# A change to a kernel

A Trainium2 kernel in Tile. Each change is traced through the code before it is run; then its result is given, and at the end why.

## The inputs

From the reference program:

~~~python
D_MODEL = 1024
BATCH = 1
SEQ = 512
DEPTH = 1
CHUNK = 64
D_MIX = D_MODEL
D_RNN = D_MIX // 2
RNN_BLOCKS = 8
RNN_BLOCK = D_RNN // RNN_BLOCKS
CONV_WIDTH = 4
RG_C = 8.0
N_HEADS = 8
HEAD_DIM = 64
D_ATTN = N_HEADS * HEAD_DIM
IDX_HEADS = 8
IDX_DIM = 64
TOPK_KEYS_MAX = 256
Q_BLOCK = 128
N_EXPERTS = 32
TOPK_EXPERTS = 4
D_FF = D_MODEL
SWIGLU_ALPHA = 1.702
SWIGLU_LIMIT = 7.0
MOE_BLOCK = 256
EPS = 1e-6
IN_SPLITS = [D_RNN, D_RNN, D_ATTN, D_ATTN, D_ATTN, IDX_HEADS * IDX_DIM, IDX_DIM, IDX_HEADS]
D_IN = sum(IN_SPLITS)
kernel_name = "hybrid_rglru_dsa_moe_adaln"
_drawn_inputs = setup_inputs
def setup_inputs(seed: int = 0) -> dict:
    key = jax.random.key(seed)
    ks = jax.random.split(key, 26)
    f32 = jnp.float32
    L = DEPTH
    def nrm(k, shape, scale):
        return jax.random.normal(k, shape, f32) * scale
    a_c = jax.random.uniform(ks[12], (L, D_RNN), f32, 0.81, 0.998)
    sig = a_c ** (1.0 / RG_C)
    return {
        "x": nrm(ks[0], (BATCH, SEQ, D_MODEL), 1.0),
        "c": nrm(ks[1], (BATCH, D_MODEL), 1.0),
        "w_ada": nrm(ks[2], (L, D_MODEL, 6 * D_MODEL), 0.5 * D_MODEL ** -0.5),
        "b_ada": nrm(ks[3], (L, 6 * D_MODEL), 0.02),
        "norm1_g": 1.0 + nrm(ks[4], (L, D_MODEL), 0.02),
        "w_in": nrm(ks[5], (L, D_MODEL, D_IN), D_MODEL ** -0.5),
        "conv_w": nrm(ks[6], (L, CONV_WIDTH, D_RNN), CONV_WIDTH ** -0.5),
        "conv_b": nrm(ks[7], (L, D_RNN), 0.02),
        "w_rg_a": nrm(ks[8], (L, RNN_BLOCKS, RNN_BLOCK, RNN_BLOCK), RNN_BLOCK ** -0.5),
        "b_rg_a": nrm(ks[9], (L, D_RNN), 0.02),
        "w_rg_x": nrm(ks[10], (L, RNN_BLOCKS, RNN_BLOCK, RNN_BLOCK), RNN_BLOCK ** -0.5),
        "b_rg_x": nrm(ks[11], (L, D_RNN), 0.02),
        "lru_lambda": jnp.log(sig) - jnp.log1p(-sig),
        "q_norm_g": 1.0 + nrm(ks[13], (L, HEAD_DIM), 0.02),
        "k_norm_g": 1.0 + nrm(ks[14], (L, HEAD_DIM), 0.02),
        "kidx_norm_g": 1.0 + nrm(ks[15], (L, IDX_DIM), 0.02),
        "rg_out_g": 1.0 + nrm(ks[16], (L, D_RNN), 0.02),
        "attn_out_g": 1.0 + nrm(ks[17], (L, D_ATTN), 0.02),
        "w_out": nrm(ks[18], (L, D_MIX, D_MODEL), D_MIX ** -0.5),
        "norm2_g": 1.0 + nrm(ks[19], (L, D_MODEL), 0.02),
        "w_router": nrm(ks[20], (L, D_MODEL, N_EXPERTS), D_MODEL ** -0.5),
        "b_router": nrm(ks[21], (L, N_EXPERTS), 0.01),
        "w1": nrm(ks[22], (L, N_EXPERTS, D_MODEL, 2 * D_FF), D_MODEL ** -0.5),
        "b1": nrm(ks[23], (L, N_EXPERTS, 2 * D_FF), 0.02),
        "w2": nrm(ks[24], (L, N_EXPERTS, D_FF, D_MODEL), D_FF ** -0.5),
        "b2": nrm(ks[25], (L, N_EXPERTS, D_MODEL), 0.02),
    }
def setup_inputs(seed=0):
    import zlib
    import numpy as np
    out = dict(_drawn_inputs(seed))
    spreads = {}
    factors = {'norm1_g': 3.487,
     'conv_b': 3.69,
     'b_rg_a': 8.0,
     'b_rg_x': 8.0,
     'q_norm_g': 8.0,
     'k_norm_g': 8.0,
     'kidx_norm_g': 4.812,
     'rg_out_g': 8.0,
     'attn_out_g': 8.0,
     'norm2_g': 3.954,
     'b_router': 7.618,
     'b1': 8.0,
     'b2': 43.744}
    for name, (base, spread) in spreads.items():
        noise = np.random.default_rng([zlib.crc32(name.encode()), seed]).standard_normal(out[name].shape)
        drawn = base * np.exp(spread * noise) if base else spread * noise
        out[name] = __import__('jax').numpy.asarray(drawn.astype(out[name].dtype))
    for name, factor in factors.items():
        out[name] = (out[name] * factor).astype(out[name].dtype)
    return out
~~~

## The kernel

This version passes the check below. Parts that the changes do not touch are left out, as marked.

~~~python
from contextlib import ExitStack
from functools import partial
import concourse.bass as bass
import concourse.tile as tile
from concourse import mybir
from concourse._compat import with_exitstack
F32 = mybir.dt.float32
F32R = mybir.dt.float32r
BF = mybir.dt.bfloat16
I32 = mybir.dt.int32
AF = mybir.ActivationFunctionType
OP = mybir.AluOpType
AX = mybir.AxisListType
PSUM = bass.MemoryType.PSUM
DRAM = bass.MemoryType.DRAM
S, D, H, HD, E, FF = 512, 1024, 8, 64, 32, 1024
NT = S // 128
KD = D // 128
EPS = 1e-6
NEG = -1.0e30
GONE = -3.0e38
LIMIT = 7.0
GLU_MAX = 6.9999532
CAP = 128
ARENA = 191
SLOT = 16
MAGIC = float(0x5F1FFFF9)
def at(ap, off, dims):
    return bass.AP(tensor=ap.tensor, offset=ap.offset + off, ap=dims)
@with_exitstack
def layer(ctx, tc, x, c, w_ada, b_ada, norm1_g, w_in, conv_w, conv_b, w_rg_a, b_rg_a, w_rg_x, b_rg_x,
# ... lines 32 to 34 left out
    V, A, T, G = nc.vector, nc.scalar, nc.tensor, nc.gpsimd
    dbg = dbg or {}
    def dump(name, t):
        if name in dbg:
            nc.gpsimd.dma_start(dbg[name], t)
    const = ctx.enter_context(tc.tile_pool(name="const", bufs=1))
    dram = ctx.enter_context(tc.tile_pool(name="dram", bufs=1, space=DRAM))
    psp = ctx.enter_context(tc.tile_pool(name="psp", bufs=1, space=PSUM))
    base = (nc.sbuf_usable_end - ARENA * 1024) // 1024 * 1024
    views = {}
    h2_d = dram.tile([S, D], F32, name="h2_d")
    mod_d = dram.tile([4, D], F32, name="mod_d")
    out_rows = out[0]
    bk = [psp.tile([128, 512], F32, name=f"bank{i}") for i in range(8)]
    turn = {}
    def bank(*which):
        n = turn[which] = turn.get(which, -1) + 1
        return bk[which[n % len(which)]]
    def mem(kb, *shape, dt=F32):
        n = 1
        for d in shape:
            n *= d
        key = (kb, n, dt)
        if key not in views:
            assert kb * 1024 % 32 == 0 and kb * 1024 + n * (2 if dt == BF else 4) <= nc.sbuf_usable_end - base
            views[key] = nc.alloc_sbuf_tensor_at(f"mem{len(views)}", [128, n], dt, offset=base + int(kb * 1024)).ap()
        v = views[key]
        if len(shape) > 1:
            names = "abcd"[:len(shape)]
            v = v.rearrange(f"p ({' '.join(names)}) -> p {' '.join(names)}", **dict(zip(names, shape)))
        return v
    def pair(kb, blocks, n, per, src):
        step = per * n / 256
        raw = [mem(kb + step * j, per, n) for j in range(blocks // per)]
        for j, t in enumerate(raw):
            src(t, slice(j * per, j * per + per))
        return raw, [mem(kb + step * j, per, n, dt=F32R) for j in range(blocks // per)]
    R = [SLOT * i for i in range(7)]
    hh, hl = mem(R[5], KD, S, dt=F32R), mem(R[6], KD, S, dt=F32R)
    qiT = mem(R[3], H, S, dt=F32R)
    zq, zk = mem(R[3], NT, 512), mem(R[3] + 8, NT, 512)
    yR, yB = mem(R[4], 4, S), mem(R[4] + 8, NT, 512)
    zv = mem(112, NT, 512)
    kiwi = mem(120, NT, HD + H)
    whi_at = (121.125, 131.375)
    wrt, cs32 = mem(139.375, KD, E), mem(140.375, KD, 32)
    xn = mem(141.625, NT, D)
    xr_gx = mem(141.625, 8, S + 3)
    xrp, gx = xr_gx[:, 0:4, :], xr_gx[:, 4:8, 0:S]
    kih, kil = mem(157.75, S, dt=F32R), mem(159.75, S, dt=F32R)
    kds = mem(161.75, S)
    rls = [mem(165.75 + 2 * j, S) for j in range(2)]
    masks = mem(169.75, 1280)
    mask = [masks[:, 64 * i * (i + 1):64 * (i + 1) * (i + 2)] for i in range(NT)]
    kh = mem(141.625, H, S, dt=F32R)
    kl = mem(161.75, 4, S, dt=F32R)
    qT = mem(174.75, H, S, dt=F32R)
    Ps = [mem(121.125 + 2 * j, S) for j in range(4)]
    PTs = [mem(129.125 + 2 * j, 4, 128) for j in range(4)]
    part = mem(R[6], NT, D)
    g1r = mem(157.75, D)
    A2r, sh2r = [mem(140.5 + 4 * j, D) for j in range(2)]
    sqB = mem(137.125, 512)
    jp = mem(187, 128, dt=I32)
    G.iota(jp, pattern=[[1, 128]], base=0, channel_multiplier=-1)
    ident = const.tile([128, 128], F32)
    V.tensor_scalar(ident, jp, 0.0, None, op0=OP.is_equal)
    later = const.tile([128, 128], BF)
    V.tensor_scalar(later, jp, 0.0, None, op0=OP.is_gt)
    onesb = const.tile([128, 128], BF)
    V.memset(onesb, 1.0)
    ones = const.tile([128, 32], F32)
    V.memset(ones, 1.0)
    slots = const.tile([128, 128], BF)
    G.iota(slots, pattern=[[1, 128]], base=0, channel_multiplier=0, allow_small_or_imprecise_dtypes=True)
    tok = const.tile([128, NT], F32)
    G.iota(tok, pattern=[[128, NT]], base=0, channel_multiplier=1, allow_small_or_imprecise_dtypes=True)
    fold = const.tile([128, E], F32)
    V.tensor_add(fold, ident[:, 0:32], ident[:, 32:64])
    V.tensor_add(fold, fold, ident[:, 64:96])
    V.tensor_add(fold, fold, ident[:, 96:128])
    def rstd_of(ss, n, name, t=None):
        if t is None:
            t = const.tile([128, 3, ss.shape[-1]], F32, name=name, tag=name, bufs=2)
        v, y, q = t[:, 0], t[:, 1], t[:, 2]
        V.tensor_scalar(v, ss, 1.0 / n, EPS, op0=OP.mult, op1=OP.add)
        yi = y.bitcast(I32)
        V.tensor_scalar(yi, v.bitcast(I32), 1, None, op0=OP.logical_shift_right)
        V.tensor_scalar(yi, yi, -1.0, MAGIC, op0=OP.mult, op1=OP.add)
        for a, b in ((0.703952253, 0.703952253 * 2.38924456), (0.5, 1.5), (0.5, 1.5)):
            V.scalar_tensor_tensor(q, y, -a, v, op0=OP.mult, op1=OP.mult)
            V.tensor_mul(q, q, y)
            V.scalar_tensor_tensor(y, q, b, y, op0=OP.add, op1=OP.mult)
        return y
    def hilo(hi, lo, src, sub=None):
        A.copy(hi, src)
        (sub or V).tensor_sub(lo, src, hi)
    def mm3(p, ah, al, bh, bl, k, n):
        T.matmul(p, ah, bh, start=(k == 0), stop=False)
        T.matmul(p, al, bh, start=False, stop=False)
        T.matmul(p, ah, bl, start=False, stop=(k == n - 1))
    for i in range(NT):
        nc.sync.dma_start(xn[:, i], x[0, i * 128:(i + 1) * 128, :])
    cc = const.tile([128, KD], F32)
# ... lines 139 to 142 left out
    def load_ada(v, k, n):
        t = ada[2 * (1 - v) + k // 4]
        nc.sync.dma_start(t[:, k % 4:k % 4 + n], wa_v[:, k:k + n, v * D:(v + 1) * D])
# ... lines 146 to 159 left out
    def load_vki(t, ks):
        nc.sync.dma_start(t[:, :, 0:256], wi_v[:, ks, 2304:2560])
        nc.sync.dma_start(t[:, :, 256:328], wi_v[:, ks, 3072:3144])
    def load_in(kb, c0, n=512):
        return pair(kb, KD, n, 2, lambda t, ks: nc.sync.dma_start(t, wi_v[:, ks, c0:c0 + n]))
    def part_of(t, a, b):
        return [v[:, :, a:b] for v in t[0]], [v[:, :, a:b] for v in t[1]]
    ss = const.tile([128, NT], F32)
    for i in range(NT):
        A.activation(mem(R[0] + 4 * i, D), xn[:, i, :], AF.Square, accum_out=ss[:, i:i + 1])
    for k in range(4, 8):
        load_ada(0, k, 1)
    w_vki = pair(R[2], KD, 328, 2, load_vki)
    w_qi = load_in(R[0], 2560)
    w_xr = load_in(R[1], 0)
    rs1 = rstd_of(ss, D, "rs1")
    for i in range(NT):
        V.tensor_scalar(xn[:, i, :], xn[:, i, :], rs1[:, i:i + 1], None, op0=OP.mult)
    xT = [mem(112 + 2 * k, S) for k in range(4)] + [mem(131.375 + 2 * k, S) for k in range(4)]
    for k in range(KD):
        p = bank(2, 3)
        for i in range(NT):
            T.transpose(p[:, i * 128:(i + 1) * 128], xn[:, i, k * 128:(k + 1) * 128], ident)
        (A.copy if k % 2 else V.tensor_copy)(xT[k], p)
    svt = const.tile([128, 67], F32)
    p0 = bank(7)
    T.transpose(p0[:, :67], sv, ident[:67, :67])
    V.tensor_copy(svt, p0[:, :67])
    bcols = svt[:, 43:67].rearrange("p (v k) -> p v k", v=3)
    cs = const.tile([128, KD], F32)
    A.activation(cs, cc, AF.Tanh, scale=0.5)
    V.scalar_tensor_tensor(cs, cs, 1.0, cc, op0=OP.add, op1=OP.mult)
    V.tensor_scalar(cs32, cs[:, :, None].to_broadcast([128, KD, 32]), 0.5, None, op0=OP.mult)
    pa = bank(6)
    for v in range(2):
# ... lines 195 to 201 left out
    for j in range(4):
        T.transpose(pt[:, j, :], ada1[:, j * 128:(j + 1) * 128], ident)
    A1 = const.tile([128, KD], F32)
    B1 = const.tile([128, KD], F32)
    for o, b, m in ((A1, 0, 0), (B1, 1, 64)):
        V.tensor_add(o.rearrange("p (g j) -> p g j", g=2), pt[:, :, m:m + 64:32].rearrange("p j g -> p g j"),
                     bcols[:, b, :].rearrange("p (g j) -> p g j", g=2))
    V.scalar_tensor_tensor(A1, A1, 1.0, bcols[:, 2, :], op0=OP.add, op1=OP.mult)
    for k in range(KD):
        h = mem(176.75 + 2 * (k % 4), S)
        (G if k % 2 else V).tensor_scalar(h, xT[k], A1[:, k:k + 1], B1[:, k:k + 1], op0=OP.mult, op1=OP.add)
        A.activation(hh[:, k, :], xT[k], AF.Identity, scale=A1[:, k:k + 1], bias=B1[:, k:k + 1])
        V.tensor_sub(hl[:, k, :], h, hh[:, k, :])
    V.tensor_scalar(svt[:, 20:28], svt[:, 20:28], 0.5, None, op0=OP.mult)
# ... lines 216 to 219 left out
    grg = lambda b: svt[:, 32 + b:33 + b]
    gat = lambda b: svt[:, 36 + b:37 + b]
    gq, gk, gki = svt[:, 40:41], svt[:, 41:42], svt[:, 42:43]
    coef = const.tile([128, 4], F32)
    A.activation(coef, svt[:, 28:32], AF.Exp, scale=-1.0)
    A.activation(coef, coef, AF.Ln, bias=1.0)
    V.tensor_scalar(coef, coef, -4.0, None, op0=OP.mult)
    npiece = [0]
    def split_in(raw, low, sub=None):
        npiece[0] += 1
        hi = mem(whi_at[(npiece[0] + 1) % 2], KD, raw[0].shape[2], dt=F32R)
        for q in range(4):
            hilo(hi[:, 2 * q:2 * q + 2], low[q], raw[q], sub)
        return hi, lambda k: low[k // 2][:, k % 2]
    def tok_piece(t, evac, sub=None):
        n = t[0][0].shape[2]
        hi, lo = split_in(*t, sub)
        for i in range(NT):
            p = bank(0, 1)
            sl = slice(i * 128, (i + 1) * 128)
            for k in range(KD):
                mm3(p[:, :n], hh[:, k, sl], hl[:, k, sl], hi[:, k, :], lo(k), k, KD)
            evac(i, p)
    def ch_piece(t, evac, b0, sub=None):
        hi, lo = split_in(*t, sub)
        for b in range(2):
            p = bank(0, 1)
            sl = slice(b * 128, (b + 1) * 128)
            for k in range(KD):
                mm3(p, hi[:, k, sl], lo(k)[:, sl], hh[:, k, :], hl[:, k, :], k, KD)
            evac(b0 + b, p)
    def halves(piece, t, evac, sub=None):
        for a in range(2):
            piece(part_of(t, 256 * a, 256 * a + 256), *evac(a), sub)
    def ev_vki(i, p):
        A.copy(zv[:, i, 256:512], p[:, 0:256])
        A.copy(kiwi[:, i, :], p[:, 256:328])
    def ev_tok(z, c0):
        return lambda i, p: A.copy(z[:, i, c0:c0 + 256], p[:, :256])
    def ev_qi(b, p):
        a, o = 2 * b, 2 * b + 1
        A.copy(qiT[0:64, a, :], p[0:64])
        V.tensor_sub(qiT[64:128, a, :], p[0:64], qiT[0:64, a, :])
        A.copy(qiT[64:128, o, :], p[64:128])
        V.tensor_sub(qiT[0:64, o, :], p[64:128], qiT[64:128, o, :])
    def ev_xr(b, p):
        A.copy(xrp[:, b, 3:], p)
    def ev_xg(b, p):
        A.copy(gx[:, b, :], p)
    hi, lo = split_in(*w_vki)
    ps = [bk[j] for j in (0, 1, 4, 5)]
# ... lines 271 to 282 left out
    ssk = const.tile([128, NT], F32)
# ... lines 284 to 291 left out
    A.activation(kih, p, AF.Copy, scale=gki)
    V.scalar_tensor_tensor(kil, p, gki, kih, op0=OP.mult, op1=OP.subtract)
    wis = const.tile([128, NT, H], F32)
    V.tensor_scalar(wis, kiwi[:, :, HD:], float(8 ** -0.5), None, op0=OP.mult)
    rl_n = [0]
    def scores(i):
        n = 128 * (i + 1)
        sc = mask[i]
        for h in range(H):
            p = bank(2, 3)
            q = qiT[:, h, i * 128:(i + 1) * 128]
            T.matmul(p[:, :n], q, kih[:, :n], start=True, stop=False)
            T.matmul(p[:, :n], q, kil[:, :n], start=False, stop=True)
            rl_n[0] += 1
            rl = rls[rl_n[0] % 2]
            A.activation(rl[:, :n], p[:, :n], AF.Relu, scale=float(HD ** -0.5))
            if h == 0:
                V.tensor_scalar(sc[:, :n], rl[:, :n], wis[:, i, 0:1], None, op0=OP.mult)
            else:
                V.scalar_tensor_tensor(sc[:, :n], rl[:, :n], wis[:, i, h:h + 1], sc[:, :n], op0=OP.mult, op1=OP.add)
        V.memset(sc[0:64, n - 64:n], NEG)
    m8s = [[const.tile([128, 8], F32, name=f"m8{i}{j}") for j in range(2)] for i in range(1, NT)]
    def select(i, r):
        sc, m8 = mask[i], m8s[i - 1][r % 2]
        V.max(m8, sc)
        V.match_replace(sc, m8, sc, GONE)
        if r == 15:
            V.tensor_scalar(sc, sc, 0.5 * GONE, NEG, op0=OP.is_gt, op1=OP.mult)
    V.memset(mask[0], 0.0)
    V.memset(mask[0][0:64, 64:128], NEG)
    bd = mem(R[4] + 8, 2, 4, 128)
    def load_bd():
        G.memset(bd, 0.0)
        for g, w in enumerate((w_rg_a, w_rg_x)):
            for s in range(2):
                nc.sync.dma_start(bd[s * 64:(s + 1) * 64, g, :, s * 64:(s + 1) * 64],
                                    w[0, s::2].rearrange("b i j -> i b j"))
    rg_u, rg_m = mem(174.75, 4, S), mem(182.75, 4, S)
    def rg_in(b):
        u, m, a = rg_u[:, b], rg_m[:, b], xrp[:, b, 3:]
        A.activation(u, xrp[:, b, 0:S], AF.Identity, scale=cw(0, b), bias=cb(b))
        for j in range(1, 4):
            V.scalar_tensor_tensor(u, xrp[:, b, j:j + S], cw(j, b), u, op0=OP.mult, op1=OP.add)
        pr, pi = bank(4, 5), bank(4, 5)
        T.matmul(pr, bd[:, 0, b, :], u, start=True, stop=True)
        T.matmul(pi, bd[:, 1, b, :], u, start=True, stop=True)
        A.activation(m, pr, AF.Tanh, scale=0.5, bias=bra(b))
        A.activation(pi, pi, AF.Tanh, scale=0.5, bias=brx(b))
        V.scalar_tensor_tensor(u, pi, 1.0, u, op0=OP.add, op1=OP.mult)
        A.activation(a, m, AF.Exp, scale=coef[:, b:b + 1], bias=coef[:, b:b + 1])
        A.activation(m, m, AF.Tanh, scale=coef[:, b:b + 1], bias=coef[:, b:b + 1])
        A.activation(pr, a, AF.Square)
        V.scalar_tensor_tensor(m, pr, 1.0, m, op0=OP.add, op1=OP.mult)
    def rg_out():
        A.activation(rg_m, rg_m, AF.Sqrt, scale=-0.25)
        A.activation(gx, gx, AF.Gelu_apprx_tanh)
        for b in range(4):
            G.tensor_mul(rg_u[:, b], rg_u[:, b], rg_m[:, b])
            V.tensor_tensor_scan(yR[:, b], xrp[:, b, 3:], rg_u[:, b], 0.0, OP.mult, OP.add)
            G.tensor_mul(yR[:, b], gx[:, b], yR[:, b])
    nld = [0]
    ats = (174.75, 182.75), (R[3], R[3] + 8, 157.75)
    def modulate(st):
# ... lines 355 to 369 left out
        if st == 0:
            V.scalar_tensor_tensor(rowf[64:128, :], rowf[64:128, :], 1.0, n2row[64:128, :], op0=OP.add, op1=OP.mult)
        nc.sync.dma_start(mod_d[2 * st:2 * st + 2, :].rearrange("v (h n) -> (v h) n", h=2), rowf[0:128:32, :])
    for i in range(1, NT):
# ... lines 374 to 387 left out
    brt = const.tile([128, E], F32)
    nc.scalar.dma_start(brt, at(b_router, 0, [[0, 128], [1, E]]))
    nc.scalar.dma_start(wrt, w_router[0].rearrange("(p k) e -> p k e", k=KD))
    b1t = const.tile([96, 2 * FF], BF)
# ... lines 392 to 394 left out
    b1o = b1f[0:96].rearrange("p (f two) -> p f two", two=2)[:, :, 1]
    G.tensor_scalar(b1o, b1o, 1.0, None, op0=OP.add)
    G.tensor_copy(b1t, b1f[0:96])
    for j in range(1, 3):
        for q in range(j, 3):
            c = slice(32 * q, 32 * q + 32)
            G.tensor_sub(b1f[c], b1f[c], b1t[c])
            G.tensor_copy(b1t[c], b1f[c])
    w_v = load_in(R[1], 2048, 256)
    dump("gx", gx)
    dump("xr", xrp)
    dump("yR", yR)
    def norm_heads(z, name, kb, tmp):
        sa = const.tile([128, NT * H], F32, name="sa" + name)
        for i in range(NT):
            sq = tmp[i % 2].rearrange("p (h d) -> p h d", h=H)
            A.activation(sq, z[:, i].rearrange("p (h d) -> p h d", h=H), AF.Square)
            V.reduce_sum(sa[:, i * H:(i + 1) * H], sq, axis=AX.X)
        return rstd_of(sa, HD, name, mem(kb, 3, NT * H)).rearrange("p (i h) -> p i h", i=NT)
    def prep_k(pr, r):
        k2 = mem(R[4] + 8 + 4 * (pr % 2), NT, 2, 2, HD)
        for i in range(NT):
            z = zk[:, i, pr * 128:(pr + 1) * 128].rearrange("p (h d) -> p h d", h=2)
            V.tensor_mul(k2[:, i], z[:, :, None, :].to_broadcast([128, 2, 2, HD]),
                         r[:, i, 2 * pr:2 * pr + 2, None, None].to_broadcast([128, 2, 2, HD]))
        for s in range(2):
            a = slice(64 * s, 64 * s + 64)
            p = bank(4, 5)
            for i in range(NT):
                T.transpose(p[:, i * 128:(i + 1) * 128], k2[:, i, s].rearrange("p a d -> p (a d)"), ident)
            A.activation(kh[:, 2 * pr + s, :], p, AF.Copy, scale=gk)
            V.scalar_tensor_tensor(kl[a, pr, :], p[a], gk[a], kh[a, 2 * pr + s, :], op0=OP.mult, op1=OP.subtract)
    def prep_q(pr):
        p = bank(4, 5)
        for i in range(NT):
            T.transpose(p[:, i * 128:(i + 1) * 128], zq[:, i, pr * 128:(pr + 1) * 128], ident)
        for s in range(2):
            a, b = slice(64 * s, 64 * s + 64), slice(64 - 64 * s, 128 - 64 * s)
            h = 2 * pr + s
            A.activation(qT[a, h, :], p[a], AF.Copy, scale=gq[a])
            V.scalar_tensor_tensor(qT[b, h, :], p[a], gq[a], qT[a, h, :], op0=OP.mult, op1=OP.subtract)
    def rows_of(t, v):
        nc.sync.dma_start(t, at(mod_d, v * D, [[0, 128], [1, D]]))
    def split_out(a, kb, g):
        raw, low = wo[a]
        hi = mem(kb, 4, D, dt=F32R)
        for b in range(4):
            G.tensor_mul(raw[b][:, 0], raw[b][:, 0], g1r)
            A.activation(hi[:, b], raw[b][:, 0], AF.Copy, scale=g(b))
            V.scalar_tensor_tensor(low[b][:, 0], raw[b][:, 0], g(b), hi[:, b], op0=OP.mult, op1=OP.subtract)
        return hi, [v[:, 0] for v in low]
    ssA = const.tile([128, NT], F32)
    mh, ml = mem(R[3] + 8, 4, S, dt=F32R), mem(R[4], 4, S, dt=F32R)
    def rg_half():
        p = bank(7)
        sq = mem(R[4] + 8, 4, S)
        for b in range(4):
            A.activation(sq[:, b], yR[:, b], AF.Square)
            T.matmul(p[32 * b:32 * b + 32, :], ones, sq[:, b], start=True, stop=True)
        V.tensor_copy(sq[:, 0], p)
        p = bank(7)
        for i in range(NT):
            T.matmul(p[:, i:i + 1], sq[:, 0, i * 128:(i + 1) * 128], fold[:, 0:1], start=True, stop=True)
        V.tensor_copy(ssA, p[:, 0:NT])
        r = rstd_of(ssA, 512, "rs1")
        for b in range(4):
            hilo(mh[:, b], ml[:, b], yR[:, b])
        wh, wl = split_out(0, R[1], grg)
        return r, wh, wl
    def rg_out_tile(i, r, wh, wl):
        for n in range(2):
            p = bank(0, 1)
            ns = slice(n * 512, (n + 1) * 512)
            for b in range(4):
                sl = slice(i * 128, (i + 1) * 128)
                mm3(p, mh[:, b, sl], ml[:, b, sl], wh[:, b, ns], wl[b][:, ns], b, 4)
            V.scalar_tensor_tensor(part[:, i, ns], p, r[:, i:i + 1], part[:, i, ns], op0=OP.mult, op1=OP.add)
    halves(tok_piece, w_k, lambda a: (ev_tok(zk, 256 * a),), G)
    rk = norm_heads(zk, "k", 191, rls)
    tok_piece(w_v, ev_tok(zv, 0))
    for pr in range(4):
        prep_k(pr, rk)
    w_q = load_in(R[2], 1024)
    wo_v = w_out[0].rearrange("(b p) n -> p b n", p=128)
    wo = [None, None]
    def load_wo(a):
        wo[a] = pair(R[2 * a], 4, D, 1, lambda t, bs: nc.sync.dma_start(t, wo_v[:, 4 * a + bs.start:4 * a + bs.stop]))
    load_wo(0)
    rows_of(g1r, 0)
    half_a = rg_half()
    halves(tok_piece, w_q, lambda a: (ev_tok(zq, 256 * a),))
    for i in range(NT):
        nc.sync.dma_start(part[:, i], x[0, i * 128:(i + 1) * 128, :])
    load_wo(1)
    rq = norm_heads(zq, "q", 191.5, [mem(174.75 + 2 * j, S) for j in range(2)])
    for i in range(NT):
        z = zq[:, i].rearrange("p (h d) -> p h d", h=H)
        (G if i % 2 else V).tensor_mul(z, z, rq[:, i, :, None].to_broadcast([128, H, HD]))
    for pr in range(4):
        prep_q(pr)
    natt = [0]
    def attend(i):
        n = 128 * (i + 1)
        ts = slice(i * 128, (i + 1) * 128)
        po = bank(6)
        sums = const.tile([128, 2, H], F32, name="sums", tag="sums", bufs=2)
        for h in range(H):
            pr, s = h // 2, h % 2
            a = slice(64 * s, 64 * s + 64)
            p = bank(2, 3)
            T.matmul(p[:, :n], qT[:, h, ts], kh[:, h, :n], start=True, stop=False)
            T.matmul(p[:, :n], qT[a, h, ts], kl[a, pr, :n], start=False, stop=True)
            natt[0] += 1
            P, PT = Ps[natt[0] % 4], PTs[natt[0] % 4]
            low = const.tile([128, 1], F32, name="low", tag="low", bufs=4)
            V.tensor_tensor_reduce(P[:, :n], p[:, :n], mask[i], -float(HD ** -0.5), 3.0e38, OP.add, OP.min, low)
            A.activation(P[:, :n], P[:, :n], AF.Exp, scale=-1.0, bias=low, accum_out=sums[:, 0, h:h + 1])
            pp = bank(4, 5)
            for j in range(i + 1):
                T.transpose(pp[:, j * 128:(j + 1) * 128], P[:, j * 128:(j + 1) * 128], ident)
            (A.copy if h % 2 else V.tensor_copy)(PT[:, 0:i + 1, :], pp[:, :n].rearrange("p (j q) -> p j q", j=i + 1))
            for j in range(i + 1):
                T.matmul(po[:, h * HD:(h + 1) * HD], PT[:, j, :], zv[:, j, h * HD:(h + 1) * HD],
                         start=(j == 0), stop=(j == i))
        V.reciprocal(sums[:, 1], sums[:, 0])
        V.tensor_mul(yB[:, i].rearrange("p (h d) -> p h d", h=H), po.rearrange("p (h d) -> p h d", h=H),
                     sums[:, 1, :, None].to_broadcast([128, H, HD]))
    selb = const.tile([128, NT, E], BF)
    gts = const.tile([128, NT, E], F32)
    c0 = const.tile([128, E], F32)
    def router_weights():
        cols = const.tile([128, 2, KD], F32, name="cols2")
        for j in range(2):
            nc.sync.dma_start(cols[:, j, :], at(mod_d, (1 + j) * D, [[KD, 128], [1, KD]]))
        p = bank(7)
        for k in range(KD):
            T.matmul(p[:, :E], cols[:, 1, k:k + 1].to_broadcast([128, 128]), wrt[:, k, :], start=(k == 0), stop=(k == KD - 1))
        V.tensor_add(c0, p[:, :E], brt)
        V.tensor_mul(wrt, wrt, cols[:, 0, :, None].to_broadcast([128, KD, E]))
    def mix_tile(i, wh, wl):
        y = yB[:, i]
        ssB = const.tile([128, 1], F32, name="ssB", tag="ssB", bufs=2)
        A.activation(sqB, y, AF.Square, accum_out=ssB)
        r = rstd_of(ssB, 512, "rB")
        bh, bl = [mem(R[4] + 4 * (i % 2) + 2 * j, 4, 128, dt=F32R) for j in range(2)]
        p = bank(4, 5).rearrange("p (b t) -> p b t", b=4)
        for b in range(4):
            T.transpose(p[:, b], y[:, b * 128:(b + 1) * 128], ident)
        hilo(bh, bl, p)
        o = part[:, i]
        for n in range(2):
            p = bank(0, 1)
            ns = slice(n * 512, (n + 1) * 512)
            for b in range(4):
                mm3(p, bh[:, b], bl[:, b], wh[:, b, ns], wl[b][:, ns], b, 4)
            V.scalar_tensor_tensor(o[:, ns], p, r, o[:, ns], op0=OP.mult, op1=OP.add)
    def router_tile(i):
        o = part[:, i]
        x2T = mem(112 + 4 * (i % 2), KD, 128)
        h2 = mem(172 + 4 * (i % 2), D)
        for q in range(2):
            p = bank(4, 5)
            for k in range(4):
                T.transpose(p[:, k * 128:(k + 1) * 128], o[:, 4 * q + k::KD], ident)
            A.copy(x2T[:, 4 * q:4 * q + 4, :], p.rearrange("p (k t) -> p k t", k=4))
        ss2 = const.tile([128, 1], F32, name="ss2", tag="ss2", bufs=2)
        A.activation(h2, o, AF.Square, accum_out=ss2)
        p = bank(7)
        for k in range(KD):
            T.matmul(p[:, :E], x2T[:, k, :], wrt[:, k, :], start=(k == 0), stop=(k == KD - 1))
        r = rstd_of(ss2, D, "r2")
        lg = const.tile([128, E], F32, name="lgr", tag="lgr", bufs=2)
        V.scalar_tensor_tensor(lg, p[:, :E], r, c0, op0=OP.mult, op1=OP.add)
        if "logits" in dbg:
            nc.gpsimd.dma_start(dbg["logits"][i * 128:(i + 1) * 128, :], lg)
        m8 = const.tile([128, 12], F32, name="m8r", tag="m8r", bufs=2)
        V.max(m8[:, 0:8], lg)
        V.tensor_scalar(m8[:, 8:12], m8[:, 0:4], -1.0, None, op0=OP.mult)
        V.memset(m8[:, 4:8], 3.0e38)
        mr = const.tile([128, E], F32, name="mr", tag="mr", bufs=2)
        V.match_replace(mr, m8[:, 0:8], lg, GONE)
        V.tensor_scalar(selb[:, i, :], mr, 0.5 * GONE, None, op0=OP.is_lt)
        st = const.tile([128, 6], F32, name="str", tag="str", bufs=2)
        A.activation(st[:, 2:6], m8[:, 0:4], AF.Exp, bias=m8[:, 8:9], accum_out=st[:, 0:1])
        A.activation(lg, lg, AF.Exp, bias=m8[:, 8:9])
        for q in range(2):
            ns = slice(q * 512, (q + 1) * 512)
            V.scalar_tensor_tensor(h2[:, ns], o[:, ns], r, A2r[:, ns], op0=OP.mult, op1=OP.mult)
            (V if q else G).tensor_add(h2[:, ns], h2[:, ns], sh2r[:, ns])
        nc.sync.dma_start(h2_d[i * 128:(i + 1) * 128, :], h2)
        V.reciprocal(st[:, 1:2], st[:, 0:1])
        V.scalar_tensor_tensor(gts[:, i, :], lg, st[:, 1:2], selb[:, i, :], op0=OP.mult, op1=OP.mult)
    for r in range(16):
        for i in (2, 3):
            select(i, r)
    upto_me = mem(191.5, 128, dt=BF)
    V.tensor_sub(upto_me, onesb, later)
    for i in (3, 2, 1, 0):
        attend(i)
    router_weights()
    for i in range(NT):
        rg_out_tile(i, *half_a)
    for t, v in ((A2r, 1), (sh2r, 2)):
        rows_of(t, v)
    half_b = split_out(1, R[5], gat)
    for i in (3, 2, 1):
        mix_tile(i, *half_b)
    router_tile(3)
    mix_tile(0, *half_b)
    for i in (2, 1, 0):
        router_tile(i)
    BT = 32
    BLOCKS = [3, 3] + [4] * 6 + [3] * 10 + [2] * 12 + [1] * 2
    ranks = {n: [r for r in range(2, E) if BLOCKS[r] == n] for n in (1, 2, 3, 4)}
    ORDER = [0, 1] + [ranks[n].pop(0) for n in [4, 2, 3, 2, 3] * 5 + [4, 2, 1, 2, 1]]
    NBS = [BLOCKS[r] for r in ORDER]
    xgs = [mem(144, D), mem(112, D), mem(116, D)]
    xTs = [mem(124 + 4 * j, KD, CAP) for j in range(2)]
    aT = mem(132, 4, 2, 128)
    biasb = [mem(136 + 2 * j, 512) for j in range(2)]
    act = mem(140, 4, 256)
    ys = [mem(120 + 2 * j, 512) for j in range(2)]
    g2h = mem(187, 512)
    b2f = mem(183, D)
    ysum = mem(189, 512)[0:64]
    gT = mem(189, S)
    nslot = [0]
    slots_at = (R[0], R[1], R[3], R[2], R[5], R[4], R[6], 148, 164)
    out_half = out_rows.rearrange("s (m n) -> (s m) n", m=2)
    idx_all = const.tile([128, E], I32)
    idx_h = const.tile([128, 2, E], I32)
    gate_h = const.tile([128, 2, E], F32)
    spread = mem(180, 256).rearrange("p (r b m t) -> p r b m t", r=2, b=2, m=2)
    mvec = const.tile([128, 1], F32)
    foldb = const.tile([128, 2], BF)
    rpos = const.tile([128, E], F32)
    tgs = [const.tile([128, 2, 8], F32, name=f"rtg{j}") for j in range(2)]
    sels = const.tile([128, NT, E], BF)
    gtss = const.tile([128, NT, E], F32)
    perm = const.tile([128, E], F32)
    permb = const.tile([128, E], BF)
    ids = const.tile([128, E], I32)
    cnt = const.tile([128, E], F32)
    pos = const.tile([128, NT, E], F32)
    pay = const.tile([128, NT, E, 5], BF)
    gone = const.tile([128, E], F32)
    for m in range(2):
        G.tensor_copy(spread[:, :, :, m, :], ident.rearrange("p (r b t) -> p r b t", r=2, b=2))
    for j in range(4):
        G.memset(mvec[32 * j:32 * j + 32], float(j % 2))
    G.tensor_copy(foldb, fold[:, 0:2])
    for t in tgs:
        G.memset(t, 0.0)
    for i in range(NT):
        G.memset(pay[:, i, :, 0], float(i))
        G.tensor_copy(pay[:, i, :, 1], tok[:, 0:1].to_broadcast([128, E]))
    for j in range(E):
        G.memset(rpos[:, j:j + 1], float(ORDER[j]))
        G.memset(gone[:, j:j + 1], float(BT * NBS[j]))
    for j in range(2):
        nc.scalar.dma_start(g2h[64 * j:64 * j + 64, :], at(mod_d, 3 * D, [[512, 2], [0, 32], [1, 512]]))
    def places(sel, gate, c0, c1):
        n = c1 - c0
        pp, pn = bank(2, 3), bank(2, 3)
        for i in range(NT):
            c = slice(i * E, i * E + n)
            for j in range(i):
                T.matmul(pp[:, c], onesb, sel[:, j, c0:c1], start=(j == 0), stop=False)
            T.matmul(pp[:, c], later, sel[:, i, c0:c1], start=(i == 0), stop=True)
            T.matmul(pn[:, c], upto_me, sel[:, i, c0:c1], start=True, stop=(i == NT - 1))
            for j in range(i + 1, NT):
                T.matmul(pn[:, c], onesb, sel[:, j, c0:c1], start=False, stop=(j == NT - 1))
        un, df, rem = [mem(150 + 0.5 * j, NT, E)[:, :, 0:n] for j in range(3)]
        V.tensor_add(un, pn[:, :NT * E].rearrange("p (i e) -> p i e", i=NT)[:, :, 0:n], tok[:, :, None].to_broadcast([128, NT, n]))
        V.tensor_sub(df, pp[:, :NT * E].rearrange("p (i e) -> p i e", i=NT)[:, :, 0:n], un)
        V.tensor_mul(df, df, sel[:, :, c0:c1])
        V.tensor_add(pos[:, :, c0:c1], df, un)
# ... lines 672 to 677 left out
    def rank_experts():
        p = bank(2, 3)
        for i in range(NT):
            T.transpose(p[0:E, i * 128:(i + 1) * 128], gts[:, i, :], ident)
        A.copy(gT[0:E], p[0:E])
        pc = bank(2, 3)
        for j in range(NT):
            T.matmul(pc[:, 0:E], onesb, selb[:, j, :], start=(j == 0), stop=(j == NT - 1))
        key = mem(151.5, 3, E)
        mine = mem(152, 8)
        V.tensor_scalar(key[:, 1], slots[:, 0:E], -1.0, float(E - 1), op0=OP.mult, op1=OP.add)
        V.tensor_scalar(key[:, 2, 0:2], key[:, 1, 0:2], float(E * 1024), None, op0=OP.mult)
        V.tensor_add(key[:, 1, 0:2], key[:, 1, 0:2], key[:, 2, 0:2])
        V.scalar_tensor_tensor(key[:, 0], pc[:, 0:E], float(E), key[:, 1], op0=OP.mult, op1=OP.add)
        V.tensor_mul(key[:, 2], key[:, 0], fold)
        V.reduce_sum(mine[:, 1:2], key[:, 2], axis=AX.X)
# ... lines 694 to 698 left out
        for i in range(NT):
            T.matmul(p[:, i * E:(i + 1) * E], gT[0:E, i * 128:(i + 1) * 128], perm[0:E], start=True, stop=True)
        T.matmul(p[:, NT * E:NT * E + E], tok[0:E, 0:1].to_broadcast([E, 128]), perm[0:E], start=True, stop=True)
        V.tensor_copy(gtss, p[:, :NT * E].rearrange("p (i e) -> p i e", i=NT))
        V.tensor_copy(ids, p[:, NT * E:NT * E + E])
        V.tensor_scalar(sels, gtss, 0.0, None, op0=OP.is_gt)
# ... lines 705 to 708 left out
    def wslot(blocks, n, src):
        nslot[0] += 1
        kb = slots_at[(nslot[0] - 1) % len(slots_at)]
        t = [mem(kb + 8 * j, blocks, n) for j in range(2)]
        for j in range(2):
            nc.sync.dma_start(t[j], src(j))
        return t
    nroute = [0]
    def route(e0, n, place=None, load=None):
# ... lines 718 to 720 left out
        for e in range(e0, e0 + n):
            oh = mem(181 + e % 2, NT, CAP, dt=BF)
            for i in range(NT):
                V.tensor_scalar(oh[:, i, :], slots, place(i, e), None, op0=OP.is_equal)
# ... lines 725 to 727 left out
        v = const.tile([128, 8, 5], F32, name="rtv", tag="rtv", bufs=2)
        nroute[0] += 1
        tg = tgs[nroute[0] % 2]
        V.tensor_copy(v[:, :n], p[:, :8 * n].rearrange("p (n c) -> p n c", c=8)[:, :, 0:5])
        V.scalar_tensor_tensor(tg[:, 0, :n], v[:, :n, 0], 128.0, v[:, :n, 1], op0=OP.mult, op1=OP.add)
        V.tensor_copy(idx_all[:, e0:e0 + n], tg[:, 0, :n])
        V.tensor_add(v[:, :n, 2], v[:, :n, 2], v[:, :n, 3])
        V.tensor_add(tg[:, 1, :n], v[:, :n, 2], v[:, :n, 4])
        p = bank(4, 5)
        for r in range(2):
            T.matmul(p[:, 16 * r:16 * r + 16], spread[:, r].rearrange("p b m t -> p (b m t)"),
                     tg.rearrange("p c e -> p (c e)"), start=True, stop=True)
        u = p[:, 0:32].rearrange("p (r c e) -> p r c e", r=2, c=2)
        V.tensor_scalar(idx_h[:, :, e0:e0 + n], u[:, :, 0, :n], 2.0, mvec, op0=OP.mult, op1=OP.add)
        V.tensor_copy(gate_h[:, :, e0:e0 + n], u[:, :, 1, :n])
    def gather(r, to, nb):
        a = slice(0, BT * nb)
        G.indirect_dma_start(out=xgs[to][a], out_offset=None, in_=h2_d,
                             in_offset=bass.IndirectOffsetOnAxis(ap=idx_all[a, r:r + 1], axis=0))
    def turn_x(j, frm, nb):
        n = BT * (4 if nb == 3 else nb)
        for q in range(2):
            p = bank(4, 5).rearrange("p (k t) -> p k t", k=4)
            for k in range(4):
                T.transpose(p[:, k, 0:n], xgs[frm][0:n, 4 * q + k::KD], ident[0:n, 0:n])
            (V.tensor_copy if q else A.copy)(xTs[j % 2][:, 4 * q:4 * q + 4, 0:n], p[:, :, 0:n])
    def bias(j, col):
        p = bank(4, 5)
        for n in range(4):
            T.matmul(p[32 * n:32 * n + 32, :], col[0:96].to_broadcast([96, 32]), b1t[:, n * 512:(n + 1) * 512], start=True, stop=True)
        A.copy(biasb[j % 2], p)
    def load_up(src):
        return [t for q in range(4) for t in wslot(1, 2 * FF, lambda j: src[:, 2 * q + j:2 * q + j + 1, :])]
    def load_down(src):
        return [t for q in range(2) for t in wslot(2, D, lambda j: src[:, 2 * q + j])]
    def up(j, w, nb):
        xT = xTs[j % 2]
        for k in range(KD):
            for b in range(nb):
                for n in range(4):
                    T.matmul(bk[b][32 * n:32 * n + 32, :], xT[:, k, BT * b:BT * b + BT], w[k][:, 0, n * 512:(n + 1) * 512],
                             start=(k == 0), stop=(k == KD - 1))
    def glu(j, nb):
        for b in range(nb):
            V.tensor_add(bk[b], bk[b], biasb[j % 2])
            u = bk[b].rearrange("p (f two) -> p f two", two=2)
            A.activation(act[:, b], u[:, :, 0], AF.Gelu_apprx_sigmoid)
            V.tensor_scalar(u[:, :, 1], u[:, :, 1], LIMIT + 1.0, 1.0 - LIMIT, op0=OP.min, op1=OP.max)
            V.scalar_tensor_tensor(act[:, b], act[:, b], GLU_MAX, u[:, :, 1], op0=OP.min, op1=OP.mult)
    def turn_act(nb):
        for r in range((nb + 1) // 2):
            p = bank(4, 5).rearrange("p (b c t) -> p b c t", b=2, c=2)
            m = min(2, nb - 2 * r)
            for b in range(m):
                for c in range(2):
                    T.transpose(p[:, b, c], act[:, 2 * r + b, c::2], ident)
            (V.tensor_copy if r else A.copy)(aT[:, 2 * r:2 * r + m], p[:, 0:m])
# ... lines 785 to 798 left out
    def add_out(j, nb):
        for h in range((nb + 1) // 2):
            a = slice(0, 64 * min(2, nb - 2 * h))
            if nb - 2 * h == 1:
                A.copy(ysum, bk[6 + h][64:128])
                V.tensor_add(ysum, bk[6 + h][a], ysum)
            V.scalar_tensor_tensor(ys[h][a], ysum if nb - 2 * h == 1 else bk[6 + h][a], gate_h[a, h, j:j + 1], g2h[a],
                                   op0=OP.mult, op1=OP.mult)
            G.indirect_dma_start(out=out_half, out_offset=bass.IndirectOffsetOnAxis(ap=idx_h[a, h, j:j + 1], axis=0),
                                 in_=ys[h][a], in_offset=None, compute_op=OP.add)
    def gated_bias():
        nc.scalar.dma_start(b2f[0:E], b2[0])
        g2r = mem(140, D)[0:E]
        nc.scalar.dma_start(g2r, at(mod_d, 3 * D, [[0, E], [1, D]]))
        V.tensor_mul(b2f[0:E], b2f[0:E], g2r)
        for i in range(NT):
            for n in range(2):
                p = bank(2, 3)
                ns = slice(n * 512, (n + 1) * 512)
                T.matmul(p, gT[0:E, i * 128:(i + 1) * 128], b2f[0:E, ns], start=True, stop=True)
                V.tensor_add(part[:, i, ns], part[:, i, ns], p)
            nc.scalar.dma_start(out_rows[i * 128:(i + 1) * 128, :], part[:, i])
# ... lines 821 to 823 left out
    def expert(j):
        if j < 2:
            return slice(j, j + 1)
        if j not in whose:
            whose[j] = nc.values_load(ids[0:1, j:j + 1], engines=[mybir.EngineType.SP], min_val=0, max_val=E - 1)
        return bass.ds(whose[j], 1)
# ... lines 830 to 859 left out
    nb = const.tile([128, E], F32)
    upto = const.tile([128, E], F32)
# ... lines 862 to 866 left out
    V.tensor_scalar(nb, over, 0.0, None, op0=OP.is_gt)
# ... lines 868 to 871 left out
    more = const.tile([128, 1], I32)
    V.tensor_copy(more, upto[:, E - 1:E])
    now = const.tile([128, 1], F32)
    V.memset(now, 0.0)
    selb1 = const.tile([128, 1], BF)
    blocks = nc.values_load(more[0:1, 0:1], min_val=0, max_val=E * S // CAP)
    with tc.For_i(0, blocks, 1):
        col = const.tile([128, 6], F32)
        ei = const.tile([128, 1], I32)
        hot = mem(112.5, E)
        V.tensor_scalar(wk, upto, now, None, op0=OP.is_le)
# ... lines 883 to 891 left out
        V.tensor_scalar(now, now, 1.0, None, op0=OP.add)
# ... lines 893 to 923 left out
_INS = ['x', 'c', 'w_ada', 'b_ada', 'norm1_g', 'w_in', 'conv_w', 'conv_b', 'w_rg_a', 'b_rg_a', 'w_rg_x', 'b_rg_x',
        'lru_lambda', 'q_norm_g', 'k_norm_g', 'kidx_norm_g', 'rg_out_g', 'attn_out_g', 'w_out', 'norm2_g',
        'w_router', 'b_router', 'w1', 'b1', 'w2', 'b2']
def kernel(**inputs):
# ... lines 928 to 932 left out
    for name in _INS:
        a = np.ascontiguousarray(inputs[name])
        arrays[f"in_{name}_dram"] = a
        args.append(nc.dram_tensor(f"in_{name}_dram", a.shape, mybir.dt.from_np(a.dtype), kind="ExternalInput").ap())
    args.append(nc.dram_tensor("out_0_dram", (1, S, D), F32, kind="ExternalOutput").ap())
# ... lines 938 to 942 left out
~~~

## The check

Each version is built for the chip and then run in the instruction-level simulator with its race detector on. The run must end, and the outputs must be finite and agree with the reference within bounds. A version can fail by a data race, a semaphore race, a deadlock, NaN or inf, wrong values, a read of memory that it has not written, or a refusal by the build. The simulator fills memory that was never written with NaN and refuses most reads of bytes that still belong to an earlier tile. Tile gives a tile its slot at its first write; tiles of one tag take their slots in the order in which the code first writes them, while other ready work may be reordered; a deadlock over slots is found when the kernel is built. The race detector takes semaphore waits and drains, with what follows from them, as order. Queue order serves between TensorE's matmuls and transposes, except in the row-tile case below; on another engine it does not order a compute instruction's write after an earlier compute instruction's read, whatever the distance. It also counts as data races, when nothing orders them, two engines on one PSUM bank and 32-partition quadrant, reads included; two matmuls from different row tiles of one tiling mode into one bank and quadrant; and two Pool instructions in which different Q7 cores both read or both write the same 16 partitions, the cores being counted from each operand's start partition. A wait on an engine's compute instruction covers its earlier compute instructions. Most reads of SBUF or PSUM bytes last written under another tensor's name are refused, padding included.

## Change 1, to the kernel above

~~~diff
--- before.py
+++ after.py
@@ -73,7 +73,7 @@
     hh, hl = mem(R[5], KD, S, dt=F32R), mem(R[6], KD, S, dt=F32R)
     qiT = mem(R[3], H, S, dt=F32R)
     zq, zk = mem(R[3], NT, 512), mem(R[3] + 8, NT, 512)
-    yR, yB = mem(R[4], 4, S), mem(R[4] + 8, NT, 512)
+    yR = mem(R[4], 4, S)
     zv = mem(112, NT, 512)
     kiwi = mem(120, NT, HD + H)
     whi_at = (121.125, 131.375)
@@ -461,14 +461,13 @@
             hilo(mh[:, b], ml[:, b], yR[:, b])
         wh, wl = split_out(0, R[1], grg)
         return r, wh, wl
-    def rg_out_tile(i, r, wh, wl):
-        for n in range(2):
-            p = bank(0, 1)
-            ns = slice(n * 512, (n + 1) * 512)
-            for b in range(4):
-                sl = slice(i * 128, (i + 1) * 128)
-                mm3(p, mh[:, b, sl], ml[:, b, sl], wh[:, b, ns], wl[b][:, ns], b, 4)
-            V.scalar_tensor_tensor(part[:, i, ns], p, r[:, i:i + 1], part[:, i, ns], op0=OP.mult, op1=OP.add)
+    def rg_out_half(i, n, r, wh, wl):
+        p = bk[0]
+        ns = slice(n * 512, (n + 1) * 512)
+        for b in range(4):
+            sl = slice(i * 128, (i + 1) * 128)
+            mm3(p, mh[:, b, sl], ml[:, b, sl], wh[:, b, ns], wl[b][:, ns], b, 4)
+        V.scalar_tensor_tensor(part[:, i, ns], p, r[:, i:i + 1], part[:, i, ns], op0=OP.mult, op1=OP.add)
     halves(tok_piece, w_k, lambda a: (ev_tok(zk, 256 * a),), G)
     rk = norm_heads(zk, "k", 191, rls)
     tok_piece(w_v, ev_tok(zv, 0))
@@ -493,32 +492,47 @@
     for pr in range(4):
         prep_q(pr)
     natt = [0]
-    def attend(i):
+    bhl = [[mem(kb + 2 * j, 4, 128, dt=F32R) for j in range(2)] for kb in (R[4] + 8, R[4] + 12, R[3], R[3] + 4)]
+    rBs = {}
+    def attend(i, filler):
         n = 128 * (i + 1)
         ts = slice(i * 128, (i + 1) * 128)
-        po = bank(6)
+        po = bank(6).rearrange("p (b t) -> p b t", b=4)
         sums = const.tile([128, 2, H], F32, name="sums", tag="sums", bufs=2)
-        for h in range(H):
-            pr, s = h // 2, h % 2
-            a = slice(64 * s, 64 * s + 64)
-            p = bank(2, 3)
-            T.matmul(p[:, :n], qT[:, h, ts], kh[:, h, :n], start=True, stop=False)
-            T.matmul(p[:, :n], qT[a, h, ts], kl[a, pr, :n], start=False, stop=True)
-            natt[0] += 1
-            P, PT = Ps[natt[0] % 4], PTs[natt[0] % 4]
-            low = const.tile([128, 1], F32, name="low", tag="low", bufs=4)
-            V.tensor_tensor_reduce(P[:, :n], p[:, :n], mask[i], -float(HD ** -0.5), 3.0e38, OP.add, OP.min, low)
-            A.activation(P[:, :n], P[:, :n], AF.Exp, scale=-1.0, bias=low, accum_out=sums[:, 0, h:h + 1])
-            pp = bank(4, 5)
+        for pr in range(4):
+            PTp = []
+            for s in range(2):
+                h = 2 * pr + s
+                a = slice(64 * s, 64 * s + 64)
+                p = bank(2, 3, 7, 1)
+                T.matmul(p[:, :n], qT[:, h, ts], kh[:, h, :n], start=True, stop=False)
+                T.matmul(p[:, :n], qT[a, h, ts], kl[a, pr, :n], start=False, stop=True)
+                natt[0] += 1
+                P, PT = Ps[natt[0] % 4], PTs[natt[0] % 4]
+                low = const.tile([128, 1], F32, name="low", tag="low", bufs=4)
+                V.tensor_tensor_reduce(P[:, :n], p[:, :n], mask[i], -float(HD ** -0.5), 3.0e38, OP.add, OP.min, low)
+                A.activation(P[:, :n], P[:, :n], AF.Exp, scale=-1.0, bias=low, accum_out=sums[:, 0, h:h + 1])
+                V.reciprocal(sums[:, 1, h:h + 1], sums[:, 0, h:h + 1])
+                V.tensor_scalar(P[:, :n], P[:, :n], sums[:, 1, h:h + 1], None, op0=OP.mult)
+                pp = bank(4, 5)
+                for j in range(i + 1):
+                    T.transpose(pp[:, j * 128:(j + 1) * 128], P[:, j * 128:(j + 1) * 128], ident)
+                A.copy(PT[:, 0:i + 1, :], pp[:, :n].rearrange("p (j q) -> p j q", j=i + 1))
+                PTp.append(PT)
             for j in range(i + 1):
-                T.transpose(pp[:, j * 128:(j + 1) * 128], P[:, j * 128:(j + 1) * 128], ident)
-            (A.copy if h % 2 else V.tensor_copy)(PT[:, 0:i + 1, :], pp[:, :n].rearrange("p (j q) -> p j q", j=i + 1))
-            for j in range(i + 1):
-                T.matmul(po[:, h * HD:(h + 1) * HD], PT[:, j, :], zv[:, j, h * HD:(h + 1) * HD],
-                         start=(j == 0), stop=(j == i))
-        V.reciprocal(sums[:, 1], sums[:, 0])
-        V.tensor_mul(yB[:, i].rearrange("p (h d) -> p h d", h=H), po.rearrange("p (h d) -> p h d", h=H),
-                     sums[:, 1, :, None].to_broadcast([128, H, HD]))
+                for s in range(2):
+                    h = 2 * pr + s
+                    T.matmul(po[64 * s:64 * s + 64, pr], zv[:, j, h * HD:(h + 1) * HD], PTp[s][:, j, :],
+                             start=(j == 0), stop=(j == i))
+            if filler:
+                filler.pop(0)()
+        bh, bl = bhl[i]
+        hilo(bh, bl, po)
+        A.activation(sqB, po.rearrange("p b t -> p (b t)"), AF.Square)
+        ps = bank(4, 5)
+        for b in range(4):
+            T.matmul(ps[:, 0:1], sqB[:, b * 128:(b + 1) * 128], ones[:, 0:1], start=(b == 0), stop=(b == 3))
+        rBs[i] = rstd_of(ps[:, 0:1], 512, "rB", const.tile([128, 3, 1], F32, name=f"rB{i}"))
     selb = const.tile([128, NT, E], BF)
     gts = const.tile([128, NT, E], F32)
     c0 = const.tile([128, E], F32)
@@ -531,23 +545,14 @@
             T.matmul(p[:, :E], cols[:, 1, k:k + 1].to_broadcast([128, 128]), wrt[:, k, :], start=(k == 0), stop=(k == KD - 1))
         V.tensor_add(c0, p[:, :E], brt)
         V.tensor_mul(wrt, wrt, cols[:, 0, :, None].to_broadcast([128, KD, E]))
-    def mix_tile(i, wh, wl):
-        y = yB[:, i]
-        ssB = const.tile([128, 1], F32, name="ssB", tag="ssB", bufs=2)
-        A.activation(sqB, y, AF.Square, accum_out=ssB)
-        r = rstd_of(ssB, 512, "rB")
-        bh, bl = [mem(R[4] + 4 * (i % 2) + 2 * j, 4, 128, dt=F32R) for j in range(2)]
-        p = bank(4, 5).rearrange("p (b t) -> p b t", b=4)
+    def mix_half(i, n, wh, wl):
+        bh, bl = bhl[i]
+        o = part[:, i]
+        p = bk[n]
+        ns = slice(n * 512, (n + 1) * 512)
         for b in range(4):
-            T.transpose(p[:, b], y[:, b * 128:(b + 1) * 128], ident)
-        hilo(bh, bl, p)
-        o = part[:, i]
-        for n in range(2):
-            p = bank(0, 1)
-            ns = slice(n * 512, (n + 1) * 512)
-            for b in range(4):
-                mm3(p, bh[:, b], bl[:, b], wh[:, b, ns], wl[b][:, ns], b, 4)
-            V.scalar_tensor_tensor(o[:, ns], p, r, o[:, ns], op0=OP.mult, op1=OP.add)
+            mm3(p, bh[:, b], bl[:, b], wh[:, b, ns], wl[b][:, ns], b, 4)
+        V.scalar_tensor_tensor(o[:, ns], p, rBs[i], o[:, ns], op0=OP.mult, op1=OP.add)
     def router_tile(i):
         o = part[:, i]
         x2T = mem(112 + 4 * (i % 2), KD, 128)
@@ -589,18 +594,20 @@
             select(i, r)
     upto_me = mem(191.5, 128, dt=BF)
     V.tensor_sub(upto_me, onesb, later)
-    for i in (3, 2, 1, 0):
-        attend(i)
+    fill = [partial(rg_out_half, i, n, *half_a) for i in range(NT) for n in range(2)]
+    attend(3, fill)
+    half_b = split_out(1, R[5], gat)
+    attend(2, fill)
     router_weights()
-    for i in range(NT):
-        rg_out_tile(i, *half_a)
     for t, v in ((A2r, 1), (sh2r, 2)):
         rows_of(t, v)
-    half_b = split_out(1, R[5], gat)
-    for i in (3, 2, 1):
-        mix_tile(i, *half_b)
+    fill = [partial(mix_half, i, n, *half_b) for i in (3, 2) for n in range(2)]
+    attend(1, fill)
+    attend(0, [])
     router_tile(3)
-    mix_tile(0, *half_b)
+    for i in (1, 0):
+        for n in range(2):
+            mix_half(i, n, *half_b)
     for i in (2, 1, 0):
         router_tile(i)
     BT = 32
~~~

### Trace

1. The diff, hunk by hunk.
   - Hunk 1 drops the name `yB` (72 to 80 KB) and keeps `yR` at 64 to 72 KB.
   - Hunk 2 turns `rg_out_tile(i)` into `rg_out_half(i, n)`, fixed on `bk[0]`.
   - Hunk 3 rewrites `attend`. It adds `bhl` (hi and lo pairs at 72, 76, 48 and 52 KB), `rBs`, a bank cycle of 2, 3, 7, 1 for the scores, and normalised `P`. `po` is held channel-major in bank 6, one filler runs per head pair, and a tail makes bh, bl, `sqB` and the rstd.
   - Hunk 4 turns `mix_tile` into `mix_half(i, n)` on `bk[n]`, reading `bhl[i]` and `rBs[i]`.
   - Hunk 5 reorders the main sequence: `attend(3)`, `split_out(1, R[5], gat)`, `attend(2)`, `router_weights()`, `rows_of` for `A2r` and `sh2r`, `attend(1)`, `attend(0)`, then the routers and the remaining mixes.

2. Does anything still need `yB`? Its writer in `attend` and its reader in `mix_tile` both go. The printed code has no other use.

3. `rg_out_half`: the `fill` list holds 4 x 2 = 8 entries. `attend(3)` pops four (i = 0, 1, with n = 0, 1) and `attend(2)` pops the other four. It reads `mh` at 56 to 64 KB and `ml` at 64 to 72 KB. `bhl[3]` is 52 to 56 KB and `bhl[2]` is 48 to 52 KB, so the tails of those two calls write just below `mh`. All half-a reads keep their bytes.

4. `bhl` against old users: 48 to 56 KB was `zq`, last read by `prep_q` before the first `attend`. 72 to 80 KB was `k2` in `prep_k` and `sq` in `rg_half`, both finished by then in program order. Each half is 4*128*4 = 2048 bytes, so bh at kb and bl at kb+2 tile exactly. `hilo(bh, bl, po)` writes them before `mix_half` reads them: `mix_half` for 3 and 2 runs inside `attend(1)`, after the tails of 3 and 2, and for 1 and 0 after both remaining calls.

5. The new product in `attend(3)`, first trip pr=0, j=0: lhsT `zv[:, 0, 0:64]` is [128, 64] and rhs `PTp[0][:, 0, :]` is [128, 128], so the output is [64, 128] at `po[0:64, 0]`. s=1 writes `po[64:128, 0]`. Do the two open groups clear each other in bank 6? The Trainium skill's PSUM page says that `first_mm` clears a bank times only the quadrants written. s=0 owns quadrants 0 and 1, and s=1 owns 2 and 3. Both have K=128, hence no separate row tiles. At pr=1 a new start clears the bits of pr=0, but that group is complete and only bits are cleared, not data. The channel is 128*pr + 64*s + d, which is the layout that the old transposes of `yB` gave.

6. Is `P` normalised correctly? `accum_out=sums[:, 0, h:h + 1]` is written first. The reciprocal then writes `sums[:, 1, h:h + 1]`, and a per-query-row multiply follows before the transpose, so the result equals the old division after the sum. `Ps` and `PTs` cycle over four with two alive per pair. Both operands are F32 in SBUF, which VectorE takes.

7. The tail: `sqB` gets squares with channels on partitions. Four matmuls of `sqB[:, b*128...]` against `ones[:, 0:1]` sum 512 channels into `ps[:, 0:1]`, [128 tokens, 1]. `ones` is fully written as [128, 32]. `rstd_of` reads one PSUM input and writes into a separately named tile `rB{i}`, which stays alive until `mix_half`. Engine accesses to `po` by ScalarE and VectorE are tracked per bank and serialised.

8. Score banks 2, 3, 7, 1: in `attend(3)` and `attend(2)` the fillers use only bank 0. In `attend(1)` the fillers use banks 0 and 1, whole groups issued between pairs. `router_weights` uses bank 7 between calls. Each group ends with its own evacuation and dependencies follow the bank, so no accumulation group is broken.

9. `split_out(1, R[5], gat)` moved before `attend(2)`: `hi` is 80 to 96 KB (formerly `hh`, last used by `w_q`), the raw weights are at 32 to 48 KB, and `g1r` is 157.75 to 161.75 KB. `kh` ends at 157.625 KB and `kl` starts at 161.75 KB, so `g1r` lies between them. This move costs attention nothing.

10. `router_weights` moved before `attend(1)`: it writes `wrt` at 139.375 to 140.375 KB and `c0`. `Ps` and `PTs` cover 121.125 to 137.125 KB and `sqB` 137.125 to 139.125 KB. No attention operand is touched.

11. `rows_of(t, v)` moved before `attend(1)`: does its destination meet anything attention still reads? `A2r, sh2r = [mem(140.5 + 4 * j, D) ...]` with D*4 = 4096 bytes gives `A2r` 140.5 to 144.5 KB and `sh2r` 144.5 to 148.5 KB. `kh = mem(141.625, H, S, dt=F32R)` is 8*512*4 = 16384 bytes, 141.625 to 157.625 KB, 2 KB a head. The overlap is 141.625 to 148.5 KB: heads 0, 1 and 2 in full and most of head 3.

12. Does anything rewrite `kh` after that? Only `prep_k` writes it, long before. `attend(1, fill)` with n=256 then issues, at h=0, `T.matmul(p[:, :n], qT[:, h, ts], kh[:, h, :n], ...)`. It reads 141.625 to 142.625 KB, wholly inside the bytes that `A2r` now holds. Can the scheduler save it by delaying the DMA? The write precedes the read in the traced order over the same addresses, so a tracked dependency forces the DMA first. Were it untracked, the pair would be unordered instead. The old order called `rows_of` after all four attends, which kept this overlay legal.

13. The remaining places: `router_tile(3)` writes `x2T` over `zv` at 116 to 120 KB and `h2` over `qT`, but only after `attend(0)`. The `fill` list for `attend(1)` has exactly four entries for four pops, and `attend(0, [])` pops none. The last mixes of 1 and 0 precede their routers. None of these fails before step 12.

14. Weighing: the steps up to `attend(2)` found no fault. The first one met is the read of `kh` head 0 in `attend(1)`, whose bytes were last written under the name of `A2r`. It does not depend on the schedule. If the read were let through, the modulation rows would serve as keys and the values for the first 256 tokens would be wrong. The simulator's refusal of such a read should come earlier than any comparison. The forecast is a refused read of another tensor's bytes.

Verdict before the run: it reads memory that it has not written, or goes out of bounds (chance of passing: 3 in 100).

### Result

The version read memory that it had not written, or went out of bounds.

~~~text
RuntimeError: Attempt to read data for sbuf tensor mem18_91 (id: 24) accessed memory that's potentially conflicting with
  - mem31_104 (line 60, id: 37)
~~~

## Trying a fix

Steps 11 and 12 found this: counting new `mem` views makes `mem18_91` `kh` and `mem31_104` `A2r`, allocated through line 60. The early `rows_of` loop set it off; `sh2r` overlaps too. Both loads must follow `attend(0, [])` and precede `router_tile(3)`, their first reader.

~~~diff
--- before.py
+++ after.py
@@ -600,9 +600,9 @@
     attend(2, fill)
     router_weights()
-    for t, v in ((A2r, 1), (sh2r, 2)):
-        rows_of(t, v)
     fill = [partial(mix_half, i, n, *half_b) for i in (3, 2) for n in range(2)]
     attend(1, fill)
     attend(0, [])
+    for t, v in ((A2r, 1), (sh2r, 2)):
+        rows_of(t, v)
     router_tile(3)
     for i in (1, 0):
~~~

Both row loads now follow the last read of `kh`, and tracked overlap holds the DMAs behind it; `router_tile(3)` still reads them afterwards. No tile or byte is added. The remaining risk is a fault that the stop hid in `attend(1)`, the mix fillers or the routers. Their banks, `bhl` ranges and filler counts look consistent, so a pass is likely. Chance of passing: 91 in 100.

The patched version passed the check.

The run confirms that the new `attend`, the fillers and the early `split_out` pass once the row loads follow `attend(0, [])`; the patched version was not run on a chip. The patch cures the fault. It gives up loading the rows before `attend(1, fill)`. Placing both views in the 0 to 32 KB that the last `rg_out_half` frees would keep that, at the price of delaying expert weights; that was not run.

## Why change 1 failed

The deciding rule is the check's: most reads of SBUF or PSUM bytes last written under another tensor's name are refused. The overlap itself comes from the code. The kernel before the change was protected by calling `rows_of` after all four attends.

A chip would be harmed too (not run): the addresses are shared, so with the DMA first, modulation rows serve as keys, and without an order it would be a race.

The trace in hindsight. The forecast was right, and steps 11 and 12 decided it: the overlap of `A2r` with `kh`, then head 0 read in `attend(1)`. One detail of step 11 is false: "most of head 3". Head 3 runs from 147.625 to 149.625 KB and `sh2r` ends at 148.5 KB, so 0.875 of 2 KB is covered, less than half. The result settles the doubt in step 12: in the simulated run the `A2r` write came before the refused read. The patched version keeps the new `attend`, the `bhl` overlays and the early `split_out`, and passes in the simulator.

To carry over. When a load into a hand-placed SBUF view is moved earlier, compute its byte range and compare it with every overlaid view that a later call still reads, here the keys in `kh`.
